# Attention pair path: joint q/k projection bank, hi/lo split tiles, half-array score matmuls, scale folded into the softmax pass, and PE warm-up scheduling

A Trainium2 kernel in Tile, reviewed for correctness before it was run.

## The reference

~~~python
import jax, jax.numpy as jnp
from jax import lax
import numpy as np
D_MODEL = 1024
BATCH = 1
SEQ = 256
DEPTH = 1
N_HEADS = 16
HEAD_DIM = D_MODEL // N_HEADS
N_MIXERS = 2
MOBA_BLOCK = 256
MOBA_TOPK = 3
MOBA_Q_CHUNK = 64
SB_Q_BLOCK = 128
NORM_EPS = 1e-6
kernel_name = "moba_stickbreaking_interleaved_hybrid"
def rms_norm(x, g):
    xf = x.astype(jnp.float32)
    y = xf * lax.rsqrt(jnp.mean(xf * xf, axis=-1, keepdims=True) + NORM_EPS)
    return (y * g.astype(jnp.float32)).astype(x.dtype)
def alibi_slopes(n_heads):
    return jnp.asarray(2.0 ** (-8.0 * np.arange(1, n_heads + 1) / n_heads), dtype=jnp.float32)
def moba_attention(q, k, v):
    b, h, s, dh = q.shape
    n_blk = -(-s // MOBA_BLOCK)
    s_pad = n_blk * MOBA_BLOCK
    pad = ((0, 0), (0, 0), (0, s_pad - s), (0, 0))
    qp, kp, vp = jnp.pad(q, pad), jnp.pad(k, pad), jnp.pad(v, pad)
    k_blk = kp.reshape(b, h, n_blk, MOBA_BLOCK, dh)
    v_blk = vp.reshape(b, h, n_blk, MOBA_BLOCK, dh)
    k_mean = jnp.mean(k_blk.astype(jnp.float32), axis=3)
    n_sel = min(MOBA_TOPK, n_blk - 1)
    n_chunks = s_pad // MOBA_Q_CHUNK
    slopes = alibi_slopes(h)
    scale = dh ** -0.5
    blk_ar = jnp.arange(MOBA_BLOCK)
    def one_chunk(idx):
        bi = idx // n_chunks
        q0 = (idx % n_chunks) * MOBA_Q_CHUNK
        qf = lax.dynamic_slice_in_dim(qp[bi], q0, MOBA_Q_CHUNK, axis=1).astype(jnp.float32)
        cur = q0 // MOBA_BLOCK
        t_pos = q0 + jnp.arange(MOBA_Q_CHUNK)
        kb, vb = k_blk[bi], v_blk[bi]
        own_k = lax.dynamic_index_in_dim(kb, cur, axis=1, keepdims=False).astype(jnp.float32)
        own_v = lax.dynamic_index_in_dim(vb, cur, axis=1, keepdims=False).astype(jnp.float32)
        s_own = cur * MOBA_BLOCK + blk_ar
        dist_own = (t_pos[:, None] - s_own[None, :]).astype(jnp.float32)
        logit_own = jnp.einsum('hqd,hkd->hqk', qf, own_k) * scale - slopes[:, None, None] * dist_own[None]
        logit_own = jnp.where((s_own[None, :] <= t_pos[:, None])[None], logit_own, -jnp.inf)
        if n_sel == 0:
            probs = jax.nn.softmax(logit_own, axis=-1)
            return jnp.einsum('hqk,hkd->hqd', probs, own_v)
        gate = jnp.einsum('hqd,hnd->hqn', qf, k_mean[bi])
        gate = jnp.where((jnp.arange(n_blk) < cur)[None, None, :], gate, -jnp.inf)
        _, sel = lax.top_k(gate, n_sel)
        sel_valid = sel < cur
        k_sel = jax.vmap(lambda kh, ih: kh[ih])(kb, sel).astype(jnp.float32)
        v_sel = jax.vmap(lambda vh, ih: vh[ih])(vb, sel).astype(jnp.float32)
        s_sel = sel[..., None] * MOBA_BLOCK + blk_ar
        dist_sel = (t_pos[None, :, None, None] - s_sel).astype(jnp.float32)
        logit_sel = jnp.einsum('hqd,hqnkd->hqnk', qf, k_sel) * scale - slopes[:, None, None, None] * dist_sel
        logit_sel = jnp.where(sel_valid[..., None], logit_sel, -jnp.inf)
        n_past = n_sel * MOBA_BLOCK
        logits = jnp.concatenate([logit_sel.reshape(h, MOBA_Q_CHUNK, n_past), logit_own], axis=-1)
        probs = jax.nn.softmax(logits, axis=-1)
        p_sel = probs[..., :n_past].reshape(h, MOBA_Q_CHUNK, n_sel, MOBA_BLOCK)
        p_own = probs[..., n_past:]
        return (jnp.einsum('hqnk,hqnkd->hqd', p_sel, v_sel)
                + jnp.einsum('hqk,hkd->hqd', p_own, own_v))
    outs = lax.map(one_chunk, jnp.arange(b * n_chunks))
    outs = outs.reshape(b, n_chunks, h, MOBA_Q_CHUNK, dh).transpose(0, 2, 1, 3, 4)
    return outs.reshape(b, h, s_pad, dh)[:, :, :s].astype(q.dtype)
def stick_breaking_attention(q, k, v):
    b, h, s, dh = q.shape
    n_qb = s // SB_Q_BLOCK
    scale = dh ** -0.5
    s_pos = jnp.arange(s)
    def one_block(idx):
        bi = idx // n_qb
        q0 = (idx % n_qb) * SB_Q_BLOCK
        qf = lax.dynamic_slice_in_dim(q[bi], q0, SB_Q_BLOCK, axis=1).astype(jnp.float32)
        z = jnp.einsum('hqd,hkd->hqk', qf, k[bi].astype(jnp.float32)) * scale
        t_pos = q0 + jnp.arange(SB_Q_BLOCK)
        strict = (s_pos[None, :] < t_pos[:, None])[None]
        log_1m_beta = jnp.where(strict, jax.nn.log_sigmoid(-z), 0.0)
        suffix = lax.cumsum(log_1m_beta, axis=2, reverse=True) - log_1m_beta
        w = jnp.where(strict, jnp.exp(jax.nn.log_sigmoid(z) + suffix), 0.0)
        return jnp.einsum('hqk,hkd->hqd', w, v[bi].astype(jnp.float32))
    outs = lax.map(one_block, jnp.arange(b * n_qb))
    outs = outs.reshape(b, n_qb, h, SB_Q_BLOCK, dh).transpose(0, 2, 1, 3, 4)
    return outs.reshape(b, h, s, dh).astype(q.dtype)
def mixer_branch(hn, w_in, w_out, mixer_id):
    b, s, d = hn.shape
    proj = jnp.einsum('bsd,de->bse', hn, w_in)
    q, k, v, z = jnp.split(proj, 4, axis=-1)
    to_heads = lambda t: t.reshape(b, s, N_HEADS, HEAD_DIM).transpose(0, 2, 1, 3)
    if mixer_id == 0:
        o = moba_attention(to_heads(q), to_heads(k), to_heads(v))
    else:
        o = stick_breaking_attention(to_heads(q), to_heads(k), to_heads(v))
    o = o.transpose(0, 2, 1, 3).reshape(b, s, d)
    return jnp.einsum('bse,ed->bsd', o * jax.nn.silu(z), w_out)
def setup_inputs(seed: int = 0) -> dict:
    key = jax.random.key(seed)
    k_x, k_g, k_in, k_out, k_f = jax.random.split(key, 5)
    x = jax.random.normal(k_x, (BATCH, SEQ, D_MODEL), jnp.float32)
    norm_g = 1.0 + 0.02 * jax.random.normal(k_g, (DEPTH, D_MODEL), jnp.float32)
    w_in = jax.random.normal(k_in, (DEPTH, D_MODEL, 4 * D_MODEL), jnp.float32) * D_MODEL ** -0.5
    w_out = jax.random.normal(k_out, (DEPTH, D_MODEL, D_MODEL), jnp.float32) * D_MODEL ** -0.5
    final_g = 1.0 + 0.02 * jax.random.normal(k_f, (D_MODEL,), jnp.float32)
    return {"x": x, "norm_g": norm_g, "w_in": w_in, "w_out": w_out, "final_g": final_g}
def reference(x, norm_g, w_in, w_out, final_g):
    h = x
    for i in range(DEPTH):
        h = h + mixer_branch(rms_norm(h, norm_g[i]), w_in[i], w_out[i], i % N_MIXERS)
    return rms_norm(h, final_g)
_drawn_inputs = setup_inputs
def setup_inputs(seed=0):
    import zlib
    import numpy as np
    out = dict(_drawn_inputs(seed))
    spreads = {}
    factors = {'norm_g': 6.975, 'final_g': 2.877}
    for name, (base, spread) in spreads.items():
        noise = np.random.default_rng([zlib.crc32(name.encode()), seed]).standard_normal(out[name].shape)
        drawn = base * np.exp(spread * noise) if base else spread * noise
        out[name] = __import__('jax').numpy.asarray(drawn.astype(out[name].dtype))
    for name, factor in factors.items():
        out[name] = (out[name] * factor).astype(out[name].dtype)
    return out
~~~

## The kernel before

This version passed the check below.

~~~python
from contextlib import ExitStack
import concourse.bass as bass
import concourse.tile as tile
from concourse import mybir
from concourse._compat import with_exitstack
from concourse.masks import make_identity
F32 = mybir.dt.float32
F32R = mybir.dt.float32r
BF16 = mybir.dt.bfloat16
AF = mybir.ActivationFunctionType
OP = mybir.AluOpType
S = 256
D = 1024
H = 16
DH = 64
P = 128
ND = D // P
NS = S // P
NP = H // 2
EPS = 1e-6
MASKED = 3.0e38
HALF = (slice(0, DH), slice(DH, P))
BLK = ((slice(0, 128), slice(128, 256)), (slice(128, 384), slice(0, 256)))
class Plan:
    def __init__(self):
        self.tasks = []
        self.last = {}
    def add(self, engine, cost, due, fn, reads=(), writes=(), lat=0.12, slack=0.0):
        n = len(self.tasks)
        deps = set()
        for r in reads:
            w, rs = self.last.setdefault(r, (None, []))
            if w is not None:
                deps.add(w)
            rs.append(n)
        for r in writes:
            w, rs = self.last.get(r, (None, []))
            deps.update(rs)
            if w is not None:
                deps.add(w)
            self.last[r] = (n, [])
        deps.discard(n)
        self.tasks.append((engine, cost, due, fn, deps, lat, slack))
        return n
    def order(self):
        n = len(self.tasks)
        left = [len(t[4]) for t in self.tasks]
        users = [[] for _ in range(n)]
        for i, t in enumerate(self.tasks):
            for d in t[4]:
                users[d].append(i)
        ready = [0.0] * n
        open_ = {}
        for i, t in enumerate(self.tasks):
            open_.setdefault(t[0], [])
            if not left[i]:
                open_[t[0]].append(i)
        free = dict.fromkeys(open_, 0.0)
        wire = 5.4
        out = []
        for _ in range(n):
            best = None
            for e, c in open_.items():
                if not c:
                    continue
                t0 = max(free[e], min(ready[i] for i in c))
                i = min((i for i in c if ready[i] <= t0), key=lambda i: (self.tasks[i][2], i))
                if best is None or (t0, i) < best:
                    best = (t0, i)
            t0, i = best
            e, cost, due, fn, deps, lat, slack = self.tasks[i]
            open_[e].remove(i)
            if e == "SP":
                free[e] = t0 + 0.43
                wire = end = max(wire, t0 + 1.9) + cost
            else:
                free[e] = end = t0 + cost
            out.append((t0, i))
            for u in users[i]:
                ready[u] = max(ready[u], end + lat + self.tasks[u][6])
                left[u] -= 1
                if not left[u]:
                    open_[self.tasks[u][0]].append(u)
        self.starts = sorted(out)
        return [self.tasks[i][3] for _, i in self.starts]
@with_exitstack
def hybrid_trunk(ctx: ExitStack, tc: tile.TileContext, x, norm_g, w_in, w_out, final_g, out):
    nc = tc.nc
    x2 = x.rearrange("b s d -> (b s) d")
    out2 = out.rearrange("b s d -> (b s) d")
    wi = w_in[0].rearrange("(t p) e -> p t e", p=P)
    wo = w_out[0].rearrange("(t p) e -> p t e", p=P)
    one = ctx.enter_context(tc.tile_pool(name="one", bufs=1))
    ps = ctx.enter_context(tc.tile_pool(name="ps", bufs=1, space=bass.MemoryType.PSUM))
    ctx.enter_context(tc.manual_schedule())
    def sb(name, shape, dtype=F32):
        return one.tile(shape, dtype, name=name)
    xs = [sb(f"xs{j}", [P, D]) for j in range(NS)]
    gr, gT = sb("gr", [ND, P]), sb("gT", [P, ND])
    warm, tabl = sb("warm", [P, 256], BF16), sb("tabl", [P, 1])
    ident, mhalf = sb("ident", [P, P]), sb("mhalf", [P, 2])
    dist, bias = sb("dist", [P, S]), sb("bias", [P, H, S])
    zs = sb("zs", [P, ND, S])
    sb("pad0", [P, 24])
    gh, gl = sb("gh", [P, ND, S], F32R), sb("gl", [P, ND, S], F32R)
    sb("pad1", [P, 16])
    nh, nlo = sb("nh", [P, ND, S], F32R), sb("nlo", [P, ND, S], F32R)
    rbc, v, fg = sb("rbc", [P, S]), sb("v", [P, NS, D]), sb("fg", [P, D])
    ss, ms, rstd = sb("ss", [P, NS]), sb("ms", [P, NS]), sb("rstd", [P, NS])
    NRAW, NSPL = 5, 5
    raw = [sb(f"raw{i}", [P, 2 * D]) for i in range(NRAW)]
    sb("pad2", [P, 24])
    wh = [sb(f"wh{i}", [P, D], F32R) for i in range(NSPL)]
    wl = [sb(f"wl{i}", [P, D], F32R) for i in range(NSPL)]
    NQ = 2
    qq = [sb(f"qq{i}", [P, 2, S], F32R) for i in range(NQ)]
    sb("pad3", [P, 16])
    kk = [sb(f"kk{i}", [P, 2, S], F32R) for i in range(NQ)]
    kl = [sb(f"kl{i}", [P, 2, S], F32R) for i in range(NQ)]
    NN = 3
    nl = [sb(f"nl{i}", [P, 2, 384]) for i in range(NN)]
    st = [sb(f"st{i}", [P, 3, 2, 2]) for i in range(NN)]
    pT = [sb(f"pT{i}", [P, 2, 384]) for i in range(2)]
    gt = [sb(f"gt{i}", [P, S]) for i in range(2)]
    sq, rf = sb("sq", [P, NS, 3]), sb("rf", [P, NS])
    bank = [ps.tile([P, 512], F32, name=f"bank{i}") for i in range(8)]
    nc.sync.dma_start(xs[0][:, :256], x2[0:P, :256])
    nc.scalar.dma_start(gr, norm_g[0].rearrange("(t p) -> t p", p=P))
    nc.scalar.dma_start(xs[1][:, :256], x2[P:, :256])
    for i in range(2):
        a = slice(i * 512, i * 512 + 512)
        nc.sync.dma_start(raw[0][:, a], wi[:, 0, 2 * D + i * 512:2 * D + i * 512 + 512])
    nc.vector.memset(warm, 0.0)
    nc.scalar.activation(tabl, warm[:, :1], AF.Silu)
    make_identity(nc, ident)
    nc.vector.memset(mhalf, -0.5)
    plan = Plan()
    add = plan.add
    V, A, G, T, Q = "DVE", "ACT", "POOL", "PE", "SP"
    def make_dist():
        nc.gpsimd.iota(dist, pattern=[[-1, S]], base=P, channel_multiplier=1,
                       allow_small_or_imprecise_dtypes=True)
        nc.gpsimd.affine_select(dist, dist, pattern=[[-1, S]], compare_op=OP.is_ge, fill=MASKED,
                                base=P, channel_multiplier=1)
    def make_bias(h):
        nc.scalar.activation(bias[:, h, :], dist, AF.Copy, scale=2.0 ** (-8.0 * (h + 1) / H))
    ROW, UNIT = 2.74, 2.73
    PAIR = 2 * UNIT + 2.5
    V0 = 5.6
    Z0 = V0 + ND * ROW
    A0 = Z0 + ND * UNIT
    O0 = A0 + NP * PAIR
    FIRST = -1000.0
    slot = {}
    loads = 0
    def next_raw():
        nonlocal loads
        loads += 1
        return (loads - 1) % NRAW
    def dma(kb, due, dst, src, writes, reads=()):
        add(Q, kb / 345.0, due, lambda: nc.sync.dma_start(dst, src), reads, writes, lat=0.15)
    def load_x(c, j):
        a = slice(c * 256, c * 256 + 256)
        dma(128, 0.2 + c, xs[j][:, a], x2[j * P:(j + 1) * P, a], [("x", c, j)])
    def load_row(key, w, t, c0, due, parts=1):
        if t % 2 == 0 and (key, t) not in slot:
            slot[key, t] = next_raw()
        s = slot[key, t] = slot[key, t - t % 2]
        n = D // parts
        for i in range(parts):
            o = (t % 2) * D + i * n
            dma(512 / parts, due, raw[s][:, o:o + n], w[:, t, c0 + i * n:c0 + i * n + n],
                [("raw", s, t % 2, k) for k in range(2)[i if parts == 2 else 0:i + 1 if parts == 2 else 2]])
    def load_cols(key, u, c0, due):
        s = next_raw()
        slot[key, u] = slot[key, u + 1] = s
        dma(1024, due, raw[s].rearrange("p (t e) -> p t e", t=ND), wi[:, :, c0:c0 + 256],
            [("raw", s, i, k) for i in range(2) for k in range(2)])
    def cols_of(key, u):
        return raw[slot[key, u]].rearrange("p (t e) -> p t e", t=ND)[:, :, (u % 2) * P:(u % 2 + 1) * P]
    def row_of(key, t):
        return raw[slot[key, t]][:, (t % 2) * D:(t % 2 + 1) * D]
    spl = {}
    nspl = 0
    def split(key, u, src, start, parts=1, grid=None):
        nonlocal nspl
        s = spl[key, u] = nspl % NSPL
        nspl += 1
        n = D // parts
        h_, l_, src = wh[s], wl[s], src
        if grid:
            h_, l_ = (t.rearrange("p (t e) -> p t e", t=grid) for t in (h_, l_))
        for i in range(parts):
            a = slice(i * n, i * n + n) if not grid else slice(0, grid)
            ks = [i] if parts == 2 else [0, 1]
            rw = [("raw", slot[key, u], h, k) for h in [u % 2] for k in ks]
            if grid:
                rw = [("raw", slot[key, u], h, k) for h in range(2) for k in range(2)]
            hi, lo, sr = h_[:, a], l_[:, a], src[:, a]
            add(A, 0.1 + 0.93 / parts, start - 3.0, lambda hi=hi, sr=sr: nc.scalar.copy(hi, sr),
                rw, [("wh", s, k) for k in ks])
            add(V, 0.15 + 1.07 / parts, start - 1.8,
                lambda lo=lo, hi=hi, sr=sr: nc.vector.tensor_sub(lo, sr, hi.bitcast(F32)),
                rw + [("wh", s, k) for k in ks], [("wl", s, k) for k in ks])
    def split_of(s, ks=(0, 1)):
        return [(w, s, k) for w in ("wh", "wl") for k in ks]
    def mm3(acc, ah, al, bh, bl, start, stop):
        nc.tensor.matmul(acc, ah, bh, start=start, stop=False)
        nc.tensor.matmul(acc, al, bh, start=False, stop=False)
        nc.tensor.matmul(acc, ah, bl, start=False, stop=stop)
    def mm3_cols(acc, ah, al, bh, bl, start, stop):
        nc.tensor.matmul(acc, ah, bh, start=start, stop=False)
        nc.tensor.matmul(acc, ah, bl, start=False, stop=False)
        nc.tensor.matmul(acc, al, bh, start=False, stop=stop)
    def row_mm(key, t, j, b, cols, ah, al, reads, due, start, stop, first=None):
        s = spl[key, t]
        n = cols.stop - cols.start
        q = slice(j * P, (j + 1) * P)
        add(T, 0.00134 * n, due,
            lambda: mm3(bank[b][:, :n], ah[:, t, q], al[:, t, q], wh[s][:, cols], wl[s][:, cols], start, stop),
            reads + split_of(s, sorted({cols.start // 512, (cols.stop - 1) // 512})), [("b", b)])
    def cols_unit(key, u, b, due):
        s = spl[key, u]
        h_, l_ = (w[s].rearrange("p (t e) -> p t e", t=ND) for w in (wh, wl))
        def step(g):
            for d in (2 * g, 2 * g + 1):
                mm3_cols(bank[b][:, :S], h_[:, d, :], l_[:, d, :], nh[:, d, :], nlo[:, d, :], d == 0, d == ND - 1)
        for g in range(4):
            add(T, 0.683, due + 0.683 * g, lambda g=g: step(g), split_of(s) + [("n", g)], [("b", b)], lat=0.25)
    add("first", 3.3, 0, lambda: None, [], ["gr"])
    add("first", 0.6, 1, lambda: None, [], [("x", 0, 0), ("x", 0, 1)])
    for k in range(2):
        add("first", 0.8, 2 + k, lambda: None, [], [("raw", 0, 0, k)])
    slot["v", 0] = next_raw()
    for i in range(9):
        add(T, 0.21, -2000 + i, lambda: nc.tensor.matmul(bank[7][:, :256], warm[:, :P], warm, start=True, stop=True),
            [], [("b", 7)])
    def g_transpose():
        nc.tensor.transpose(bank[6][:, :ND], gr, ident[:ND, :ND])
    def x_transpose(c):
        for d in (2 * c, 2 * c + 1):
            for j in range(NS):
                o = (d % 2) * S + j * P
                nc.tensor.transpose(bank[4 + c % 2][:, o:o + P], xs[j][:, d * P:(d + 1) * P], ident)
    def x_of(d):
        return bank[4 + d // 2 % 2][:, (d % 2) * S:(d % 2) * S + S]
    load_row("v", wi, 1, 2 * D, 0.3)
    for c in range(1, 4):
        for j in range(NS):
            load_x(c, j)
        load_row("v", wi, c + 1, 2 * D, 0.3 + c)
    for t in range(5, ND):
        load_row("v", wi, t, 2 * D, 0.3 + t)
    add(T, 0.1, FIRST + 1, g_transpose, ["gr"], [("b", 6)], lat=0.25)
    add(V, 0.17, 0, lambda: nc.vector.tensor_copy(gT, bank[6][:, :ND]), [("b", 6)], ["gT"])
    for c in range(4):
        add(T, 0.45, FIRST if c == 0 else V0 + 2 * ROW * c - 2.3, lambda c=c: x_transpose(c), [("x", c, 0), ("x", c, 1)], [("b", 4 + c % 2)], lat=0.25)
        for d in (2 * c, 2 * c + 1):
            due = V0 + ROW * d - 3.2
            add(A, 0.42, due, lambda d=d: nc.scalar.activation(zs[:, d, :], x_of(d), AF.Copy, scale=gT[:, d:d + 1]),
                [("b", 4 + c % 2), "gT"], [("zs", d)])
            add(V, 0.27, due + 0.5, lambda d=d: nc.vector.tensor_copy(gh[:, d, :], zs[:, d, :]),
                [("zs", d)], [("gh", d)])
            add(V, 0.42, due + 1.0,
                lambda d=d: nc.vector.tensor_sub(gl[:, d, :], zs[:, d, :], gh[:, d, :].bitcast(F32)),
                [("zs", d), ("gh", d)], [("gl", d)])
            split("v", d, row_of("v", d), V0 + ROW * d, parts=2 if d == 0 else 1)
            for n in range(2):
                for j in range(NS):
                    row_mm("v", d, j, 2 * j + n, slice(n * 512, n * 512 + 512), gh, gl, [("gh", d), ("gl", d)],
                           V0 + ROW * d + 0.7 * (2 * n + j), d == 0, d == ND - 1)
    for j in range(NS):
        add(A, 1.3, V0 + 9 + 2 * j,
            lambda j=j: nc.scalar.activation(v[:, j, :], xs[j], AF.Square, accum_out=ss[:, j:j + 1]),
            [("x", c, j) for c in range(4)], [("v", j, 0), ("v", j, 1), ("ss", j)])
    add(V, 0.14, V0 + 12, lambda: nc.vector.tensor_scalar(ms, ss, 1.0 / D, EPS, op0=OP.mult, op1=OP.add),
        [("ss", 0), ("ss", 1)], ["ms"])
    add(G, 0.8, V0 + 12, lambda: nc.gpsimd.tensor_tensor(rstd, ms, mhalf, op=OP.pow), ["ms"], ["rstd"])
    def spread():
        for j in range(NS):
            nc.tensor.transpose(bank[6][:, j * P:(j + 1) * P], rstd[:, j:j + 1].to_broadcast([P, P]), ident)
    add(T, 0.22, FIRST, spread, ["rstd"], [("b", 6)], lat=0.25, slack=0.2)
    add(A, 0.4, V0 + 13, lambda: nc.scalar.copy(rbc, bank[6][:, :S]), [("b", 6)], ["rbc"])
    for c in range(4):
        a = slice(2 * c, 2 * c + 2)
        z2 = [("zs", 2 * c), ("zs", 2 * c + 1)]
        due = Z0 - 5 + c
        add(V, 0.62, due, lambda a=a: nc.vector.tensor_mul(zs[:, a, :], zs[:, a, :],
                                                         rbc.unsqueeze(1).to_broadcast([P, 2, S])), ["rbc"] + z2, z2)
        add(A, 0.63, due + 0.7, lambda a=a: nc.scalar.copy(nh[:, a, :], zs[:, a, :]), z2, [("nhi", c)])
        add(V, 0.62, due + 1.4,
            lambda a=a: nc.vector.tensor_sub(nlo[:, a, :], zs[:, a, :], nh[:, a, :].bitcast(F32)),
            z2 + [("nhi", c)], [("n", c)])
    for n in range(2):
        for j in range(NS):
            b, a = 2 * j + n, slice(n * 512, n * 512 + 512)
            if j == 0:
                add(A, 0.69, Z0 + 1 + n, lambda b=b, a=a, j=j: nc.scalar.activation(
                    v[:, j, a], bank[b], AF.Copy, scale=rstd[:, j:j + 1]), [("b", b), "rstd"], [("v", j, n)])
            else:
                add(V, 0.69, Z0 + 1 + n, lambda b=b, a=a, j=j: nc.vector.tensor_scalar(
                    v[:, j, a], bank[b], rstd[:, j:j + 1], None, op0=OP.mult), [("b", b), "rstd"], [("v", j, n)])
    for i in range(ND):
        start = Z0 + UNIT * i
        if i % 2 == 0:
            load_cols("z", i, 3 * D + i * P, start - 12)
        split("z", i, cols_of("z", i), start, grid=ND)
        b = 4 + i % 2
        cols_unit("z", i, b, start)
        add(A, 0.42, start + UNIT + 1, lambda i=i, b=b: nc.scalar.activation(zs[:, i, :], bank[b][:, :S], AF.Silu),
            [("b", b), "silu"], [("zs", i)])
        if i == 0:
            add(G, 1.0, 5.0, make_dist, [("gh", 1)], ["dist"])
            for k in range(NQ):
                add(G, 0.5, 6.0 + k, lambda k=k: nc.gpsimd.memset(kl[k].bitcast(F32), 0.0), [("gh", 1)], [("kl", k), ("kl", k, 0), ("kl", k, 1)])
        for h in (2 * i, 2 * i + 1):
            add(A, 0.4, Z0 + 1.3 * h, lambda h=h: make_bias(h), ["dist"], [("bias", h)])
    add(A, 1.5, A0 + 3, lambda: nc.scalar.activation(tabl, warm[:, :1], AF.Exp), [], ["silu", "exp"])
    dma(512, A0 - 12, fg, bass.AP(tensor=final_g.tensor, offset=final_g.offset, ap=[[0, P], [1, D]]), ["fg"])
    def hi_q(p, b):
        for a in range(2):
            nc.scalar.activation(qq[p % NQ][HALF[a], a, :], bank[b][HALF[a], :S], AF.Copy, scale=-(DH ** -0.5))
    def lo_q(p, b):
        t = qq[p % NQ]
        for a in range(2):
            nc.vector.scalar_tensor_tensor(t[HALF[1 - a], a, :], bank[b][HALF[a], :S], -(DH ** -0.5),
                                           t[HALF[a], a, :].bitcast(F32), op0=OP.mult, op1=OP.subtract)
    def hi_k(p, b, a):
        nc.scalar.copy(kk[p % NQ][HALF[a], a, :], bank[b][HALF[a], :S])
    def dup_k(p, a):
        t = kk[p % NQ].bitcast(F32)
        nc.sync.dma_start(t[HALF[1 - a], a, :], t[HALF[a], a, :])
    def lo_k(p, b, a):
        nc.vector.tensor_sub(kl[p % NQ][HALF[a], a, :], bank[b][HALF[a], :S],
                             kk[p % NQ][HALF[a], a, :].bitcast(F32))
    def scores(p):
        for a in range(2):
            for o, q, k in ((slice(0, 128), slice(0, 128), slice(0, 128)),
                            (slice(128, 384), slice(128, 256), slice(0, 256))):
                l = qq[p % NQ][:, a, q]
                nc.tensor.matmul(bank[4 + a][:, o], l, kk[p % NQ][:, a, k], start=True, stop=False)
                nc.tensor.matmul(bank[4 + a][:, o], l, kl[p % NQ][:, a, k], start=False, stop=True)
    def softmax_max(p, a):
        for i, (o, b) in enumerate(BLK):
            nc.vector.tensor_tensor_reduce(nl[p % NN][:, a, o], bank[4 + a][:, o], bias[:, 2 * p + a, b], scale=1.0,
                                           scalar=3.0e38, op0=OP.add, op1=OP.min,
                                           accum_out=st[p % NN][:, 0, a, i:i + 1])
    def softmax_exp(p, a):
        for i, (o, b) in enumerate(BLK):
            nc.scalar.activation(nl[p % NN][:, a, o], nl[p % NN][:, a, o], AF.Exp, scale=-1.0,
                                 bias=st[p % NN][:, 0, a, i:i + 1], accum_out=st[p % NN][:, 1, a, i:i + 1])
    def softmax_norm(p):
        s_, r = st[p % NN][:, 1], st[p % NN][:, 2]
        nc.vector.reciprocal(r, s_)
        for i, (o, b) in enumerate(BLK):
            t = nl[p % NN][:, :, o]
            nc.vector.tensor_mul(t, t, r[:, :, i:i + 1].to_broadcast([P, 2, o.stop - o.start]))
    def probs_t(p, a, b):
        for i in range(3):
            nc.tensor.transpose(bank[b][:, i * P:(i + 1) * P], nl[p % NN][:, a, i * P:(i + 1) * P], ident)
    def pv(p):
        for j, o, q in ((0, slice(0, S), slice(0, S)), (1, slice(P, S), slice(S, 384))):
            for a in range(2):
                h = 2 * p + a
                nc.tensor.matmul(bank[7][HALF[a], o], v[:, j, h * DH:(h + 1) * DH], pT[p % 2][:, a, q],
                                 start=j == 0, stop=j == 1)
    for p in range(NP):
        base = A0 + PAIR * p
        if p % 2 == 0:
            load_cols("q", p, p * P, base - 12)
            load_cols("k", p, D + p * P, base - 9)
        bq, bk = (2 * p) % 3, (2 * p + 1) % 3
        split("q", p, cols_of("q", p), base, grid=ND)
        split("k", p, cols_of("k", p), base + UNIT, grid=ND)
        cols_unit("q", p, bq, base)
        cols_unit("k", p, bk, base + UNIT)
        E = base + 2 * UNIT + 0.3
        L = E - (0, 0, 0, 0, 0, 0, 3, 9)[p]
        n, m = p % NQ, p % NN
        add(A, 0.81, base + UNIT + 0.9, lambda p=p, b=bq: hi_q(p, b), [("b", bq)], [("qh", n)])
        add(V, 0.84, base + UNIT + 1.9, lambda p=p, b=bq: lo_q(p, b), [("b", bq), ("qh", n)], [("ql", n)])
        for a in range(2):
            add(A, 0.38, L + 0.4 + 0.4 * a, lambda p=p, b=bk, a=a: hi_k(p, b, a), [("b", bk)], [("kh", n, a)])
            add(Q, 0.2, L + 0.8 + 0.4 * a, lambda p=p, a=a: dup_k(p, a), [("kh", n, a)], [("kd", n, a)])
            add(V, 0.42, L + 1.0 + 0.4 * a, lambda p=p, b=bk, a=a: lo_k(p, b, a), [("b", bk), ("kh", n, a)],
                [("kl", n, a)])
        add(T, 0.97, FIRST + E, lambda p=p: scores(p),
            [("qh", n), ("ql", n)] + [(w, n, a) for w in ("kh", "kd", "kl") for a in range(2)] + [("kl", n)],
            [("b", 4), ("b", 5)], lat=0.25, slack=0.3)
        for a in range(2):
            h = 2 * p + a
            add(V, 0.58, L + 4.2 + 0.8 * a, lambda p=p, a=a: softmax_max(p, a), [("b", 4 + a), ("bias", h)],
                [("nl", m, a)])
            add(A, 1.05, L + 5.4 + 1.2 * a, lambda p=p, a=a: softmax_exp(p, a), [("nl", m, a), "exp"],
                [("e", m, a)])
        add(V, 1.6, L + 8.4, lambda p=p: softmax_norm(p), [("e", m, 0), ("e", m, 1)], [("pn", m)])
        for a in range(2):
            b = (3, 6)[a] if p < NP - 1 else (6, 5)[a]
            add(T, 0.34, FIRST + E + 6 + a, lambda p=p, a=a, b=b: probs_t(p, a, b), [("pn", m)],
                [("b", b), ("nl", m, a), ("e", m, a)], lat=0.25, slack=0.3)
            add(A, 0.45, L + 10 + 0.5 * a, lambda p=p, a=a, b=b: nc.scalar.copy(pT[p % 2][:, a, :], bank[b][:, :384]),
                [("b", b)], [("pT", p % 2, a)])
        add(T, 0.9, FIRST + E + 9, lambda p=p: pv(p),
            [("pT", p % 2, 0), ("pT", p % 2, 1)] + [("v", j, p // 4) for j in range(NS)], [("b", 7)], lat=0.25, slack=0.3)
        add(V, 0.43, L + 13, lambda p=p: nc.vector.tensor_mul(gt[p % 2], bank[7][:, :S], zs[:, p, :]),
            [("b", 7), ("zs", p)], [("gt", p % 2)])
        add(A, 0.41, L + 13.6, lambda p=p: nc.scalar.copy(gh[:, p, :], gt[p % 2]), [("gt", p % 2)], [("gh", p)])
        add(G, 0.75, E + 14.2,
            lambda p=p: nc.gpsimd.tensor_sub(gl[:, p, :], gt[p % 2], gh[:, p, :].bitcast(F32)),
            [("gt", p % 2), ("gh", p)], [("gl", p)])
    PIECES = ([(0, slice(0, 512)), (1, slice(512, 1024))],
              [(2, slice(0, 512)), (3, slice(512, 768)), (4, slice(768, 1024))])
    for t in range(ND):
        load_row("o", wo, t, 0, O0 + ROW * min(t, 4) - 12)
    def o_mm(t, j, b, cols, due):
        row_mm("o", t, j, b, cols, gh, gl, [("gh", t), ("gl", t)], due, t == 0, t == ND - 1)
    for t in range(4):
        split("o", t, row_of("o", t), O0 + ROW * t)
        k = 0
        for j in range(NS):
            for b, cols in PIECES[j]:
                o_mm(t, j, b, cols, O0 + ROW * t + 0.5 * k)
                k += 1
    for t in range(4, ND):
        split("o", t, row_of("o", t), O0 + 4 * ROW + 0.9 * (t - 4))
    due = O0 + 4 * ROW
    for j in range(NS):
        s = next_raw()
        tail = raw[s]
        rw = [("raw", s, i, k) for i in range(2) for k in range(2)]
        r = rf[:, j:j + 1]
        rows = slice(j * P, (j + 1) * P)
        hs, ys = [], []
        for t, (b, cols) in enumerate(PIECES[j]):
            for d in range(4, ND):
                o_mm(d, j, b, cols, due)
                due += 0.7
            w = cols.stop - cols.start
            c = 0.12 + w / 900.0
            hh, y = tail[:, D + cols.start:D + cols.stop], tail[:, cols]
            hs.append(hh)
            ys.append(y)
            xc = xs[j][:, cols]
            add(V, c, due, lambda hh=hh, b=b, w=w, xc=xc: nc.vector.tensor_add(hh, bank[b][:, :w], xc),
                [("b", b)] + [("y", 0, 1)] * j, [("hh", j, t)] + rw)
            if t < 2:
                add(A, c + 0.2, due + 1, lambda hh=hh, xc=xc, j=j, t=t: nc.scalar.activation(
                    xc, hh, AF.Square, scale=D ** -0.5, accum_out=sq[:, j, t:t + 1]), [("hh", j, t)], [("sq", j, t)])
            else:
                add(V, c + 0.1, due + 0.1, lambda hh=hh, xc=xc, j=j: nc.vector.tensor_tensor_reduce(
                    xc, hh, hh, scale=1.0 / D, scalar=ms[:, j:j + 1], op0=OP.mult, op1=OP.add,
                    accum_out=sq[:, j, 2:3]), [("hh", j, t), ("ms", j)], [("sq", j, t)])
            if t == 1:
                add(V, 0.15, due + 1.5, lambda j=j: nc.vector.scalar_tensor_tensor(
                    ms[:, j:j + 1], sq[:, j, 0:1], EPS, sq[:, j, 1:2], op0=OP.add, op1=OP.add),
                    [("sq", j, 0), ("sq", j, 1), "rstd"], [("ms", j)])
        if j == 0:
            add(G, 0.8, due, lambda r=r: nc.gpsimd.tensor_tensor(r, ms[:, 0:1], mhalf[:, :1], op=OP.pow),
                [("ms", j)], [("rf", j)])
            for t in range(2):
                add(V, 0.75, due + 3 + t, lambda t=t, r=r, hs=hs, ys=ys: nc.vector.scalar_tensor_tensor(
                    ys[t], hs[t], r, fg[:, t * 512:t * 512 + 512], op0=OP.mult, op1=OP.mult),
                    [("rf", j), ("hh", j, t), "fg"], [("y", j, t)])
            add(Q, 1.5, due + 4, lambda tail=tail, rows=rows: nc.sync.dma_start(out2[rows, :], tail[:, :D]),
                [("y", j, 0), ("y", j, 1)], ["out0"])
            continue
        add(G, 0.8, due, lambda r=r: nc.gpsimd.tensor_tensor(r, sq[:, 1, 2:3], mhalf[:, :1], op=OP.pow),
            [("sq", j, 2)], [("rf", j)])
        for t in range(2):
            add(V, 0.4 + 0.3 * (1 - t), due + 1 if t else due - 1.5, lambda t=t, hs=hs, ys=ys: nc.vector.tensor_mul(
                ys[t], hs[t], fg[:, PIECES[1][t][1]]),
                [("hh", j, t), "fg"] + [("sq", j, 2)] * t, [("hg", t)])
        add(V, 0.48, due + 2, lambda r=r, hs=hs, ys=ys: nc.vector.scalar_tensor_tensor(
            ys[2], hs[2], r, fg[:, 768:D], op0=OP.mult, op1=OP.mult), [("rf", j), ("hh", j, 2), "fg"], [("y", j, 2)])
        add(Q, 0.5, due + 3, lambda rows=rows, ys=ys: nc.sync.dma_start(out2[rows, 768:D], ys[2]), [("y", j, 2)],
            ["out3"])
        add(V, 0.35, due + 2.1, lambda r=r, ys=ys: nc.vector.tensor_scalar(ys[1], ys[1], r, None, op0=OP.mult),
            [("rf", j), ("hg", 1)], [("y", j, 1)])
        add(Q, 0.5, due + 3.1, lambda rows=rows, ys=ys: nc.sync.dma_start(out2[rows, 512:768], ys[1]), [("y", j, 1)],
            ["out2"])
        add(A, 0.7, due + 2, lambda r=r, ys=ys: nc.scalar.activation(ys[0], ys[0], AF.Copy, scale=r),
            [("rf", j), ("hg", 0)], [("y", j, 0)])
        add(A, 0.45, due + 2.5, lambda rows=rows, ys=ys: nc.scalar.dma_start(out2[rows, 0:512], ys[0]), [("y", j, 0)],
            ["out1"])
    for fn in plan.order():
        fn()
_INS = ["x", "norm_g", "w_in", "w_out", "final_g"]
_OUTS = [((1, 256, 1024), "float32")]
def kernel(**inputs):
    import numpy as _np
    import concourse.bacc as _bacc
    import concourse.tile as _tile
    from concourse import mybir as _mybir
    from concourse.bass_utils import run_bass_kernel_spmd as _run
    nc = _bacc.Bacc("TRN2", target_bir_lowering=False, num_devices=1)
    arrays, args = {}, []
    for name in _INS:
        a = _np.ascontiguousarray(inputs[name])
        arrays[f"in_{name}_dram"] = a
        args.append(nc.dram_tensor(f"in_{name}_dram", a.shape, _mybir.dt.from_np(a.dtype), kind="ExternalInput").ap())
    for i, (shape, dtype) in enumerate(_OUTS):
        dt = _mybir.dt.from_np(_np.dtype(dtype))
        args.append(nc.dram_tensor(f"out_{i}_dram", shape, dt, kind="ExternalOutput").ap())
    with _tile.TileContext(nc) as tc:
        hybrid_trunk(tc, *args)
    r = _run(nc, [arrays], core_ids=[0])
    got = tuple(r.results[0][f"out_{i}_dram"] for i in range(len(_OUTS)))
    return got[0]
~~~

## The change

Each head pair now projects q into the left half and k into the right half of one PSUM bank, so one ACT copy and one DVE subtract produce the float32r high and low parts of both. Scores are formed per head from three 64-row matmuls (high·high, high·low, low·high), with the two heads on different row halves of the array and in different banks. This removes the stacked q layout, the k duplication DMA and the zeroed k-low tile. The factor −1/8 moves into `tensor_tensor_reduce`, the ALiBi bias is pre-multiplied by −8, and extra dummy matmuls keep the PE warm while the first loads land.

~~~diff
--- before.py
+++ after.py
@@ -17,9 +17,9 @@
 ND = D // P
 NS = S // P
 NP = H // 2
 EPS = 1e-6
-MASKED = 3.0e38
+MASKED = 1.0e30
 HALF = (slice(0, DH), slice(DH, P))
 BLK = ((slice(0, 128), slice(128, 256)), (slice(128, 384), slice(0, 256)))
 class Plan:
     def __init__(self):
@@ -111,23 +111,21 @@
     raw = [sb(f"raw{i}", [P, 2 * D]) for i in range(NRAW)]
     sb("pad2", [P, 24])
     wh = [sb(f"wh{i}", [P, D], F32R) for i in range(NSPL)]
     wl = [sb(f"wl{i}", [P, D], F32R) for i in range(NSPL)]
-    NQ = 2
-    qq = [sb(f"qq{i}", [P, 2, S], F32R) for i in range(NQ)]
-    sb("pad3", [P, 16])
-    kk = [sb(f"kk{i}", [P, 2, S], F32R) for i in range(NQ)]
-    kl = [sb(f"kl{i}", [P, 2, S], F32R) for i in range(NQ)]
+    NQ = 3
+    qkh = [sb(f"qkh{i}", [P, 2, S], F32R) for i in range(NQ)]
+    qkl = [sb(f"qkl{i}", [P, 2, S], F32R) for i in range(NQ)]
     NN = 3
     nl = [sb(f"nl{i}", [P, 2, 384]) for i in range(NN)]
     st = [sb(f"st{i}", [P, 3, 2, 2]) for i in range(NN)]
     pT = [sb(f"pT{i}", [P, 2, 384]) for i in range(2)]
     gt = [sb(f"gt{i}", [P, S]) for i in range(2)]
     sq, rf = sb("sq", [P, NS, 3]), sb("rf", [P, NS])
     bank = [ps.tile([P, 512], F32, name=f"bank{i}") for i in range(8)]
     nc.sync.dma_start(xs[0][:, :256], x2[0:P, :256])
+    nc.scalar.dma_start(xs[1][:, :256], x2[P:, :256])
     nc.scalar.dma_start(gr, norm_g[0].rearrange("(t p) -> t p", p=P))
-    nc.scalar.dma_start(xs[1][:, :256], x2[P:, :256])
     for i in range(2):
         a = slice(i * 512, i * 512 + 512)
         nc.sync.dma_start(raw[0][:, a], wi[:, 0, 2 * D + i * 512:2 * D + i * 512 + 512])
     nc.vector.memset(warm, 0.0)
@@ -142,9 +140,9 @@
                        allow_small_or_imprecise_dtypes=True)
         nc.gpsimd.affine_select(dist, dist, pattern=[[-1, S]], compare_op=OP.is_ge, fill=MASKED,
                                 base=P, channel_multiplier=1)
     def make_bias(h):
-        nc.scalar.activation(bias[:, h, :], dist, AF.Copy, scale=2.0 ** (-8.0 * (h + 1) / H))
+        nc.scalar.activation(bias[:, h, :], dist, AF.Copy, scale=-(DH ** 0.5) * 2.0 ** (-8.0 * (h + 1) / H))
     ROW, UNIT = 2.74, 2.73
     PAIR = 2 * UNIT + 2.5
     V0 = 5.6
     Z0 = V0 + ND * ROW
@@ -218,24 +216,26 @@
         q = slice(j * P, (j + 1) * P)
         add(T, 0.00134 * n, due,
             lambda: mm3(bank[b][:, :n], ah[:, t, q], al[:, t, q], wh[s][:, cols], wl[s][:, cols], start, stop),
             reads + split_of(s, sorted({cols.start // 512, (cols.stop - 1) // 512})), [("b", b)])
-    def cols_unit(key, u, b, due):
+    def cols_unit(key, u, b, due, half=0):
         s = spl[key, u]
         h_, l_ = (w[s].rearrange("p (t e) -> p t e", t=ND) for w in (wh, wl))
         def step(g):
             for d in (2 * g, 2 * g + 1):
-                mm3_cols(bank[b][:, :S], h_[:, d, :], l_[:, d, :], nh[:, d, :], nlo[:, d, :], d == 0, d == ND - 1)
+                mm3_cols(bank[b][:, half * S:half * S + S], h_[:, d, :], l_[:, d, :], nh[:, d, :], nlo[:, d, :], d == 0, d == ND - 1)
         for g in range(4):
             add(T, 0.683, due + 0.683 * g, lambda g=g: step(g), split_of(s) + [("n", g)], [("b", b)], lat=0.25)
     add("first", 3.3, 0, lambda: None, [], ["gr"])
     add("first", 0.6, 1, lambda: None, [], [("x", 0, 0), ("x", 0, 1)])
     for k in range(2):
         add("first", 0.8, 2 + k, lambda: None, [], [("raw", 0, 0, k)])
     slot["v", 0] = next_raw()
-    for i in range(9):
-        add(T, 0.21, -2000 + i, lambda: nc.tensor.matmul(bank[7][:, :256], warm[:, :P], warm, start=True, stop=True),
-            [], [("b", 7)])
+    def keep_warm(n, due, reads=()):
+        for i in range(n):
+            add(T, 0.21, due + 0.01 * i, lambda: nc.tensor.matmul(bank[7][:, :256], warm[:, :P], warm,
+                                                                      start=True, stop=True), reads, [("b", 7)], lat=0.0)
+    keep_warm(10, -2000)
     def g_transpose():
         nc.tensor.transpose(bank[6][:, :ND], gr, ident[:ND, :ND])
     def x_transpose(c):
         for d in (2 * c, 2 * c + 1):
@@ -250,11 +250,14 @@
             load_x(c, j)
         load_row("v", wi, c + 1, 2 * D, 0.3 + c)
     for t in range(5, ND):
         load_row("v", wi, t, 2 * D, 0.3 + t)
-    add(T, 0.1, FIRST + 1, g_transpose, ["gr"], [("b", 6)], lat=0.25)
+    add(T, 0.1, FIRST - 1, g_transpose, ["gr"], [("b", 6)], lat=0.25)
     add(V, 0.17, 0, lambda: nc.vector.tensor_copy(gT, bank[6][:, :ND]), [("b", 6)], ["gT"])
+    keep_warm(2, FIRST - 0.5, ["gr"])
     for c in range(4):
+        if c == 1:
+            keep_warm(7, FIRST + 2, [("b", 4)])
         add(T, 0.45, FIRST if c == 0 else V0 + 2 * ROW * c - 2.3, lambda c=c: x_transpose(c), [("x", c, 0), ("x", c, 1)], [("b", 4 + c % 2)], lat=0.25)
         for d in (2 * c, 2 * c + 1):
             due = V0 + ROW * d - 3.2
             add(A, 0.42, due, lambda d=d: nc.scalar.activation(zs[:, d, :], x_of(d), AF.Copy, scale=gT[:, d:d + 1]),
@@ -310,40 +313,28 @@
         add(A, 0.42, start + UNIT + 1, lambda i=i, b=b: nc.scalar.activation(zs[:, i, :], bank[b][:, :S], AF.Silu),
             [("b", b), "silu"], [("zs", i)])
         if i == 0:
             add(G, 1.0, 5.0, make_dist, [("gh", 1)], ["dist"])
-            for k in range(NQ):
-                add(G, 0.5, 6.0 + k, lambda k=k: nc.gpsimd.memset(kl[k].bitcast(F32), 0.0), [("gh", 1)], [("kl", k), ("kl", k, 0), ("kl", k, 1)])
         for h in (2 * i, 2 * i + 1):
             add(A, 0.4, Z0 + 1.3 * h, lambda h=h: make_bias(h), ["dist"], [("bias", h)])
     add(A, 1.5, A0 + 3, lambda: nc.scalar.activation(tabl, warm[:, :1], AF.Exp), [], ["silu", "exp"])
     dma(512, A0 - 12, fg, bass.AP(tensor=final_g.tensor, offset=final_g.offset, ap=[[0, P], [1, D]]), ["fg"])
-    def hi_q(p, b):
-        for a in range(2):
-            nc.scalar.activation(qq[p % NQ][HALF[a], a, :], bank[b][HALF[a], :S], AF.Copy, scale=-(DH ** -0.5))
-    def lo_q(p, b):
-        t = qq[p % NQ]
-        for a in range(2):
-            nc.vector.scalar_tensor_tensor(t[HALF[1 - a], a, :], bank[b][HALF[a], :S], -(DH ** -0.5),
-                                           t[HALF[a], a, :].bitcast(F32), op0=OP.mult, op1=OP.subtract)
-    def hi_k(p, b, a):
-        nc.scalar.copy(kk[p % NQ][HALF[a], a, :], bank[b][HALF[a], :S])
-    def dup_k(p, a):
-        t = kk[p % NQ].bitcast(F32)
-        nc.sync.dma_start(t[HALF[1 - a], a, :], t[HALF[a], a, :])
-    def lo_k(p, b, a):
-        nc.vector.tensor_sub(kl[p % NQ][HALF[a], a, :], bank[b][HALF[a], :S],
-                             kk[p % NQ][HALF[a], a, :].bitcast(F32))
+    def hi_qk(p, b):
+        nc.scalar.copy(qkh[p % NQ].rearrange("p a s -> p (a s)"), bank[b])
+    def lo_qk(p, b):
+        nc.vector.tensor_sub(qkl[p % NQ].rearrange("p a s -> p (a s)"), bank[b],
+                             qkh[p % NQ].rearrange("p a s -> p (a s)").bitcast(F32))
     def scores(p):
-        for a in range(2):
-            for o, q, k in ((slice(0, 128), slice(0, 128), slice(0, 128)),
-                            (slice(128, 384), slice(128, 256), slice(0, 256))):
-                l = qq[p % NQ][:, a, q]
-                nc.tensor.matmul(bank[4 + a][:, o], l, kk[p % NQ][:, a, k], start=True, stop=False)
-                nc.tensor.matmul(bank[4 + a][:, o], l, kl[p % NQ][:, a, k], start=False, stop=True)
+        h_, l_ = qkh[p % NQ], qkl[p % NQ]
+        for o, q, k in ((slice(0, 128), slice(0, 128), slice(0, 128)),
+                        (slice(128, 384), slice(128, 256), slice(0, 256))):
+            for i, (l, r) in enumerate(((h_, h_), (h_, l_), (l_, h_))):
+                for a in range(2):
+                    nc.tensor.matmul(bank[4 + a][:, o], l[HALF[a], 0, q], r[HALF[a], 1, k],
+                                     start=i == 0, stop=i == 2)
     def softmax_max(p, a):
         for i, (o, b) in enumerate(BLK):
-            nc.vector.tensor_tensor_reduce(nl[p % NN][:, a, o], bank[4 + a][:, o], bias[:, 2 * p + a, b], scale=1.0,
+            nc.vector.tensor_tensor_reduce(nl[p % NN][:, a, o], bank[4 + a][:, o], bias[:, 2 * p + a, b], scale=-DH ** -0.5,
                                            scalar=3.0e38, op0=OP.add, op1=OP.min,
                                            accum_out=st[p % NN][:, 0, a, i:i + 1])
     def softmax_exp(p, a):
         for i, (o, b) in enumerate(BLK):
@@ -368,26 +359,20 @@
         base = A0 + PAIR * p
         if p % 2 == 0:
             load_cols("q", p, p * P, base - 12)
             load_cols("k", p, D + p * P, base - 9)
-        bq, bk = (2 * p) % 3, (2 * p + 1) % 3
+        b = p % 3
         split("q", p, cols_of("q", p), base, grid=ND)
         split("k", p, cols_of("k", p), base + UNIT, grid=ND)
-        cols_unit("q", p, bq, base)
-        cols_unit("k", p, bk, base + UNIT)
+        cols_unit("q", p, b, base)
+        cols_unit("k", p, b, base + UNIT, 1)
         E = base + 2 * UNIT + 0.3
         L = E - (0, 0, 0, 0, 0, 0, 3, 9)[p]
         n, m = p % NQ, p % NN
-        add(A, 0.81, base + UNIT + 0.9, lambda p=p, b=bq: hi_q(p, b), [("b", bq)], [("qh", n)])
-        add(V, 0.84, base + UNIT + 1.9, lambda p=p, b=bq: lo_q(p, b), [("b", bq), ("qh", n)], [("ql", n)])
-        for a in range(2):
-            add(A, 0.38, L + 0.4 + 0.4 * a, lambda p=p, b=bk, a=a: hi_k(p, b, a), [("b", bk)], [("kh", n, a)])
-            add(Q, 0.2, L + 0.8 + 0.4 * a, lambda p=p, a=a: dup_k(p, a), [("kh", n, a)], [("kd", n, a)])
-            add(V, 0.42, L + 1.0 + 0.4 * a, lambda p=p, b=bk, a=a: lo_k(p, b, a), [("b", bk), ("kh", n, a)],
-                [("kl", n, a)])
-        add(T, 0.97, FIRST + E, lambda p=p: scores(p),
-            [("qh", n), ("ql", n)] + [(w, n, a) for w in ("kh", "kd", "kl") for a in range(2)] + [("kl", n)],
-            [("b", 4), ("b", 5)], lat=0.25, slack=0.3)
+        add(A, 0.63, L + 0.4, lambda p=p, b=b: hi_qk(p, b), [("b", b)], [("qkh", n)])
+        add(V, 0.70, L + 1.0, lambda p=p, b=b: lo_qk(p, b), [("b", b), ("qkh", n)], [("qkl", n)])
+        add(T, 0.95, FIRST + E, lambda p=p: scores(p), [("qkh", n), ("qkl", n)], [("b", 4), ("b", 5)],
+            lat=0.25, slack=0.3)
         for a in range(2):
             h = 2 * p + a
             add(V, 0.58, L + 4.2 + 0.8 * a, lambda p=p, a=a: softmax_max(p, a), [("b", 4 + a), ("bias", h)],
                 [("nl", m, a)])
~~~

## The check

The check is the build for the chip, then a run in the instruction-level simulator with its race detector on. The run must end, and the outputs must be finite and agree with the reference within bounds. The ways it can end:

A. it passes
B. a data race: two accesses to the same memory (SBUF, PSUM or DRAM) that nothing orders, a PSUM bank conflict among them
C. a semaphore race: a wait that different increments can meet, or an increment or clear that is not ordered with a wait and can change what the wait sees
D. deadlock or hang: instructions wait on each other for ever, whether the build finds the cycle, the simulator stops, or the run times out
E. NaN or inf turns up in an output or on the way
F. wrong values: finite, but they differ from the reference by more than the check allows
G. a read of memory that was never written or still holds another tile's data, or an access out of bounds
H. the build refuses the kernel: no space, an operand or instruction that the hardware rules do not allow, or a check of the builder such as low-precision accumulation
I. the chip stops the program with an error

## The review, before the run

**PSUM sharing in bank p % 3 (highest risk).** q goes to columns 0:256 and k to 256:512. Each group's first matmul has `start=True`, which clears the written bits of the whole bank. The Trainium skill's PSUM page says only bits are cleared, not data, so this is safe if the q group has finished before k starts.
- Every step is added with `[("b", b)]` as a write, so `Plan.add` chains q g0..g3, then k g0..g3. No interleaving is possible.
- `hi_qk` reads `("b", b)` and so follows k g3. All 512 columns are written by then.
- `lo_qk` also reads `("qkh", n)`, so ACT and DVE do not read the bank together.
- Pair p+3 writes the bank only after both readers.
- The old `scores` already opened a second group in a bank and later read the first group's columns.

**Bank handover.** Banks 0–2 come from the v rows, whose evacuations read `("b", b)`. They later go to the output projection under the same key. Bank 4/5 users (x transposes, z units, scores, last `probs_t`, output piece 4) are all keyed too.

**Score matmuls.** `l[HALF[a], 0, q]` is [64,128] and `r[HALF[a], 1, k]` is [64,128] or [64,256]. Both operands start at partition 0 or 64.
- The output starts at partition 0 with 128 rows, so float32r needs no column tile.
- Head 0 writes only bank 4 and head 1 only bank 5, so the two row tiles never write one bank.
- Columns 0:128 finish their three terms before the `start` for 128:384.
- Rows 0–63 of the projection are head 2p and rows 64–127 are head 2p+1, for q and k alike.
- The three terms equal the old stacked sum, so precision is unchanged.

**Buffers.** `qkh` and `qkl` have three copies each. `hi_qk(p)` writes `("qkh", n)` after `lo_qk(p-3)` and `scores(p-3)`; `lo_qk` follows the earlier scores through `("qkl", n)`. Both tiles are fully written, so removing the zero memset leaves no unwritten bytes. Space is 6 × 2 KiB, the same as the old 2 × 3 × 2 KiB, minus `pad3`.

**Scale and mask.** `scale=-DH ** -0.5` parses as −0.125. The bias is −8·slope·dist, so (raw + bias)·(−0.125) = −raw/8 + slope·dist, the old quantity.
- With `MASKED = 1.0e30` the largest bias is about −5.7e30, giving +7.1e29. The smallest-slope head gives about 3.9e27. Both are finite, lose the min, and exp to 0.
- The old 3e38 times 5.66 would have overflowed; the constant was changed with it.
- The diagonal is never masked, so every row has a finite min.
- The init 3.0e38 still exceeds every value.

**Warm-up matmuls.** `keep_warm` writes bank 7 only, from the zeroed `warm`. Bank 7 has no reader before `pv`, which starts its own groups. The extra reads (`"gr"`, `("b", 4)`) only add ordering. With `lat=0.0`, cost 0.21 still makes successors start strictly later, so sorted emission stays topological and no cycle arises.

**Closures and loads.** `b` is reassigned in the pair loop, but lambdas bind `b=b` and `cols_unit` takes it by value. `half` is a parameter. Swapping the `gr` and `xs[1]` loads changes only arrival order. `dup_k` and the old keys have no remaining users.

**Least trusted place.** This is the order of operations inside `tensor_tensor_reduce`. If `scale` multiplied only `in0`, the bias sign and size would be wrong and the mask would invert. The existing use with `scale=1.0 / D` and a `ms` init shows that scale is applied before the reduction and not to the init, but with a multiply it cannot show whether the sum or only `in0` is scaled. The paired changes to bias and `MASKED` fit (in0 op0 in1)·scale. Second is float32r on a 64-row tile at partition 64, a form the old kernel did not use.

Chances: A 87%, B 2%, C 0.5%, D 1%, E 1%, F 5%, G 1%, H 2%, I 0.5%.

Forecast: A.

## The result

The version passed the check. It also gave the right result on a Trainium2 chip.

## Which parts matter

Each of these was run through the same check:

- the change without its part at lines 128 to 146 (from `nc.scalar.dma_start(gr, norm_g[0].rearrange("(t p) -> t p", p=P))`) of the kernel before: gave wrong values ("output 0 (1, 256, 1024): relative error 1.401e+00 (under 2e-2 is asked for); farthest at (0, 33, 867): -9.153404235839844 for 11.453397750854492")
- the change without its part at lines 235 to 257 (from `for i in range(9):`) of the kernel before: passed the check

## Why

**Scale in the softmax pass.** `softmax_max` passes `scale=-DH ** -0.5` with `op0=OP.add`, and `make_bias` supplies −8·slope·dist. If the scale covers the sum, the result is (raw − 8·slope·dist)·(−0.125) = −raw/8 + slope·dist, the quantity the old pair of lines gave.

The run without lines 128 to 146 settles how the scale applies. That part holds the `make_bias` change as well as the swap of two loads. Without it the bias is +slope·dist under the new scale.
- If the scale covers the sum, the result is −raw/8 − slope·dist/8. A masked key then gets a huge negative number, wins the `min`, and takes the softmax.
- If the scale covered `in0` only, that run would have computed the correct −raw/8 + slope·dist.

It gave a relative error of 1.401e+00, and the full change passed. Both agree with a scale on the sum. The two edits are one change in two places: by the code either alone gives a wrong expression, and the scale without the new bias is the case that was run. That the load swap plays no part in the failure follows from the code; it was not run alone.

**Mask constant.** The steepest slope is 2^−0.5, so the largest bias magnitude is 5.66e30, and 7.1e29 after the scale. The gentlest slope, 2^−8, leaves about 3.9e27. Both are finite, lie under the init `scalar=3.0e38`, and are far above any real logit, so `Exp` returns 0. The old 3.0e38 times 5.66 is about 1.7e39, past the fp32 range. Whether an infinite bias would have failed the check was not run.

**q and k in one bank.** `cols_unit("q", p, b, base)` fills columns 0:256 and `cols_unit("k", p, b, base + UNIT, 1)` fills 256:512. Each starts with `d == 0` as its start flag. The Trainium skill's PSUM page says such a matmul clears the written bits of the whole bank, on the quadrants it writes (here all four), but leaves the data. Every step declares `[("b", b)]` as a write, so all q steps precede all k steps. Had k's first step come between q steps, k's start would have made the next q matmul overwrite its partial sum (not run).

**Scores.** The loop order is column range, then term, then head. In each bank the three terms of 0:128 finish before the start of 128:384. With the terms outermost, the second start would clear the first range's bits and lose its first term (not run). The heads use different row halves of the array but write `bank[4 + a]`, so two row tiles never share a bank. The skill's PSUM page lists that sharing as a collision.

**Precision and coverage.** The products are high·high, high·low and low·high, the same three that the old stacked layout produced. `hi_qk` and `lo_qk` each write all 512 columns of their tile, so the removed `memset` of `kl` leaves nothing unwritten.

**Reuse.** With `NQ = 3`, `hi_qk` of pair p+3 writes `("qkh", n)`, which `lo_qk` and `scores` of pair p read; the plan places it after both.

**Warm-up.** The run without lines 235 to 257 passed, so the extra dummy matmuls are not needed for a pass. Bank 7 is next read after `pv`, whose groups begin with their own start.

No run isolates the bank sharing, the score order or the buffer count. For those the code and the clean pass of the whole are the evidence.

## On a chip

A simulator pass alone leaves open whether the chip treats float32r matmuls on 64-row tiles starting at partition 64, two row tiles at work with separate banks, and bits cleared under finished columns as the simulator does. The PSUM rules cited above support the last two; the float32r form of the first rests on nothing shown except the result. This version gave the right result on a Trainium2 chip, so for these inputs the question is closed.

## The review in hindsight

The forecast of A was right. The deciding step was to treat `scale`, the −8 in `make_bias` and `MASKED` as one change and recompute the logit: "(raw + bias)·(−0.125) = −raw/8 + slope·dist".

The review also named the right place to doubt, the order of operations inside `tensor_tensor_reduce`, and said plainly that the older `scale=1.0 / D` call cannot show whether the sum or only `in0` is scaled. It closed the doubt only by noting that the paired edits fit one reading. The run without the `make_bias` part later showed that this reading is the true one.

Its account of the shared bank rested on the correct two facts: clearing touches bits and not data, and the `("b", b)` key chains the q steps before the k steps. Its claim that the warm-up matmuls touch no live data agrees with the passes with and without them.

## What to carry to other kernels

When a scale factor moves from an operand into a fused instruction, recompute the whole expression, with the sign of every addend and the size of the mask constant. The run without the `make_bias` edit shows that one missing half gives finite but badly wrong values. When two accumulation groups share a PSUM bank and a 32-partition quadrant, check that the first has issued its last matmul before the second's start, since a start clears the written bits of the whole bank on the quadrants it writes, but not the data. When matmuls of one tiling mode run on different row halves of the array, check that their outputs go to different banks or different 32-partition quadrants, or that a wait or an explicit drain stands between them.
